# Transformer layer with delta-rule and windowed attention, gated merge and feed-forward

A Trainium2 kernel in Tile, and a series of changes to it. Each change is traced through the code, then its result is given.

The kernel walks a sequence of 2048 tokens in blocks of 512 and computes, per block, normalisation, four delta-rule heads, windowed attention, a gated merge and a feed-forward part. Operands of most large products are split into a high and a low `F32R` part, so that three matmuls stand for one; later blocks form nearly all up-projections from seven half-size products instead of eight. `drive` interleaves a dense generator with side generators by an estimated clock, and the tensor engine keeps the order in which the matmuls are issued. Most working tiles share the 60 slots of tag `u`, raw weights use tag `wraw`, split weights tag `whl`, and prepared weights are parked in tiles of the pool `kp`. Tile derives the waits between engines and DMAs from the accesses to each tile.

## The inputs

The reference program's inputs, by name, type and shape:

~~~text
x: float32 [1, 2048, 1024]
attn_norm: float32 [1, 1024]
w_in: float32 [1, 1024, 4872]
dn_conv: float32 [1, 4, 1536]
dn_a_log: float32 [1, 4]
dn_dt_bias: float32 [1, 4]
dn_out_norm: float32 [1, 128]
swa_q_norm: float32 [1, 64]
swa_k_norm: float32 [1, 64]
swa_sinks: float32 [1, 8]
rel_bias: float32 [32, 8]
w_branch_dn: float32 [1, 512, 1024]
w_branch_swa: float32 [1, 512, 1024]
w_out: float32 [1, 1024, 1024]
ffn_norm: float32 [1, 1024]
w_gate: float32 [1, 1024, 2816]
w_up: float32 [1, 1024, 2816]
w_down: float32 [1, 2816, 1024]
~~~

## The kernel

This version passes the check below. Parts that the changes do not touch are left out, as marked.

~~~python
from contextlib import ExitStack
import numpy as np
import concourse.bass as bass
import concourse.tile as tile
from concourse import mybir
from concourse._compat import with_exitstack
F32 = mybir.dt.float32
F32R = mybir.dt.float32r
I32 = mybir.dt.int32
AF = mybir.ActivationFunctionType
ALU = mybir.AluOpType
AX = mybir.AxisListType
P = 128
S = 2048
D = 1024
KT = D // P
TB = 512
NT = TB // P
NB = S // TB
NH = 4
NQ = 8
DH = 64
DFF = 2816
NF = DFF // P
FSPLIT = (4, 4, 4, 4, 6)
NU = 60
ND = 6
WR = 6
WB = 6
PLAIN = 2
BUSY = 12
READS = 600
PSUB = 2
LANES = 2
GATES_AT = 2
PRIO = 300
HOP = 220
SLACK = 30
EPS = 1e-6
NEG = -1e30
C_ID, C_SL, C_U, C_BS, C_M16, C_M32, C_BLK = range(7)
C_I16 = 7 * P
NCST = 7 * P + 16
PARS = (KT, KT, 48, 1, 2, 2 * NH, NQ)
KEYS = (
    [("dn", h, ty) for h in range(NH) for ty in range(4)] + [("sq", u) for u in range(4)]
    + [("g", m, a) for m in range(KT) for a in range(2)] + [("br", a, j) for a in range(2) for j in range(KT // 2)]
    + [("wo", hf, u) for hf in range(2) for u in range(4)]
    + [("up", f, a) for f in range(NF) for a in range(2)]
    + [("down", part, hf, u) for part in range(len(FSPLIT)) for hf in range(2) for u in range(FSPLIT[part] // 2)])
UNITS = {k: i for i, k in enumerate(KEYS)}
class Estimate:
    def __init__(self):
        self.now = 0.0
        self.done = 0.0
        self.free = {}
        self.ready = {}
        self.banks = {}
        self.seq = 0
    def bank(self):
        return min(self.banks.values())[1] + HOP if len(self.banks) == 8 else 0.0
    def note(self, eng, name, args, kw):
        aps = [(k, a) for k, a in list(enumerate(args)) + list(kw.items()) if hasattr(a, "tensor")]
        outs = [a for k, a in aps if k in ("out", "accum_out", 0) and (k or "out" not in kw)]
        ins = [a for k, a in aps if not any(a is o for o in outs)]
        n = max(int(np.prod([d[1] for d in list(a.ap)[1:]])) for _, a in aps)
        start = max([self.now, self.free.get(eng, 0.0)] + [self.ready.get(a.tensor.name, 0.0) + HOP for a in ins])
        if eng == "tensor":
            n = int(np.prod([d[1] for d in list(outs[0].ap)[1:]]))
            f32 = any(a.dtype == F32 for a in ins)
            end = start + max(n / 2.4 * (1 if not f32 else 2 if name == "transpose" else 4), 107 if f32 or n > 64 else 53)
            self.now = end
        else:
# ... lines 74 to 85 left out
    def __init__(self, obj, est, name=None):
        self.obj, self.est, self.name = obj, est, name
    def __getattr__(self, k):
        f = getattr(self.obj, k)
        if self.name is None:
            return Noted(f, self.est, k) if k in ("vector", "scalar", "gpsimd", "tensor") else f
        if k == "dma_start":
            return f
        def call(*args, **kw):
            r = f(*args, **kw)
            self.est.note(self.name, k, args, kw)
            return r
        return call
class Emitter:
    def __init__(self, ctx, tc, ins, out, nblocks):
# ... lines 101 to 105 left out
        pool = lambda name, bufs, **kw: ctx.enter_context(tc.tile_pool(name=name, bufs=bufs, **kw))
# ... lines 107 to 120 left out
    def u(self, shape, dt=F32, name="u"):
        return self.up.tile([P] + list(shape), dt, name=name, tag="u")
    def d(self, shape, dt=F32, name="d"):
        return self.dp.tile([P] + list(shape), dt, name=name, tag="d")
    def pair(self, name):
        return [self.u([TB], F32R, name=name) for _ in range(2)]
    def tiny(self, shape, name, bufs=2):
        return self.tp.tile([P] + list(shape), F32, name=name, tag=name, bufs=bufs)
    def acc(self):
        return self.pacc.tile([P, TB], F32, name="acc", tag="acc")
    def aux(self):
        return self.pacc.tile([P, TB], F32, name="aux", tag="acc")
    def load_raw(self, src, n=TB):
        raw = self.wp.tile([P, 528], F32, name="wraw", tag="wraw", bufs=WR)
        self.raw.sync.dma_start(out=raw[:, :n], in_=src)
        return raw[:, :n]
    def either(self):
        self.nsub += 1
        return self.raw.gpsimd if self.block and self.nsub % PSUB else self.raw.vector
    def split_raw(self, r, n=TB):
        t = self.wp.tile([P, 2, 528], F32R, name="whl", tag="whl", bufs=WB)
        hi, lo = t[:, 0, :n], t[:, 1, :n]
        self.raw.scalar.activation(hi, r, AF.Copy)
        self.either().tensor_tensor(out=lo, in0=r, in1=hi, op=ALU.subtract)
        return t
    def keep(self, t, shape):
        d = self.kp.tile([P] + shape, F32, name="wk", tag="wk%d" % self.nkept)
        self.nkept += 1
        self.unstored.append((d, t))
        return d
    def store_kept(self):
        for d, t in self.unstored:
            self.raw.sync.dma_start(out=d, in_=t)
        self.unstored = []
    def load_kept(self, d, n=TB):
        t = self.wp.tile([P, 2, 528], F32R, name="whl", tag="whl", bufs=WB)
        self.raw.sync.dma_start(out=t[:, :, :n].bitcast(F32), in_=d)
        return t
    def weights(self, key, a):
        n = (a * 264 if key[0] == "skv" else 1024) // 2
        h = a // 2
        src = self.w_skv[key[1]] if key[0] == "skv" else self.w_all[UNITS[key]]
        hl = []
        if key in self.kept:
            self.store_kept()
            ts = [self.load_kept(d, n) for d in self.kept[key]]
        else:
            raws = [self.load_raw(src[:, j * n:(j + 1) * n], n) for j in range(2)]
            self.store_kept()
            ts = [self.split_raw(r, n) for r in raws]
            if self.nblocks > 1:
                self.kept[key] = [self.keep(t[:, :, :n].bitcast(F32), [2, n]) for t in ts]
        for t in ts:
            hl.append([t[:, e, :n].rearrange("p (a m) -> p a m", a=h) for e in range(2)])
        return lambda k: (hl[k // h][0][:, k % h], hl[k // h][1][:, k % h])
    def quad(self, keys, m, h):
        return self.w_all[UNITS[keys[m]]][:, h * TB:(h + 1) * TB]
    def four(self, keys, ready):
        v, gp = self.raw.vector, self.raw.gpsimd
        got = {n: self.load_raw(self.quad(keys, m, h))
               for n, m, h in (("A11", 0, 0), ("A12", 0, 1), ("A21", 1, 0), ("A22", 1, 1))}
        self.store_kept()
        kept = self.kept[keys] = {}
        def group(m):
            hl = []
            for h in range(2):
                n = "A%d%d" % (m + 1, h + 1)
                t = self.split_raw(got[n])
                if n in ready:
                    kept[n] = self.keep(t[:, :, :TB].bitcast(F32), [2, TB])
                hl.append([t[:, e, :TB].rearrange("p (a m) -> p a m", a=4) for e in range(2)])
            return lambda k: (hl[k // 4][0][:, k % 4], hl[k // 4][1][:, k % 4])
        def sums():
            for n, x, y, op, eng in (("S1", "A21", "A22", ALU.add, v), ("S2", "S1", "A11", ALU.subtract, v),
                                     ("S3", "A11", "A21", ALU.subtract, gp), ("S4", "A12", "S2", ALU.subtract, gp)):
                got[n] = self.u([TB], name="ws")
                eng.tensor_tensor(out=got[n], in0=got[x], in1=got[y], op=op)
                kept[n] = self.keep(got[n], [TB])
        return group, sums
    def seven(self, keys):
        own = {"A11": (0, 0), "A12": (0, 1), "A22": (1, 1)}
        self.store_kept()
        def of(name):
            kept = self.kept[keys].get(name)
            if name in own and kept is not None:
                t = self.load_kept(kept)
            else:
                t = self.split_raw(self.load_raw(self.quad(keys, *own[name]) if name in own else kept))
            return [t[:, e, :TB].rearrange("p (a m) -> p a m", a=4) for e in range(2)]
        return of
    def product(self, ps, w, H, operand, start=True):
        mm = self.nc.tensor.matmul
        for k in range(4):
            hi, lo = H[k][operand]
            for i, (l, r) in enumerate(((w[0], hi), (w[0], lo), (w[1], hi))):
                mm(ps, l[:, k], r, start=start and k == 0 and i == 0, stop=k == 3 and i == 2, skip_group_check=not start)
            yield 0
    def mm3(self, ps, lh, ll, rh, rl, first, last):
        mm = self.nc.tensor.matmul
        mm(ps, lh, rh, start=first, stop=False)
        mm(ps, lh, rl, start=False, stop=False)
        mm(ps, ll, rh, start=False, stop=last)
    def chan_gemm(self, ps, w, acts, k0=0):
        n = len(acts)
        for k, a in enumerate(acts):
            self.mm3(ps, *w(k0 + k), a[0], a[1], k == 0, k == n - 1)
            yield 0
    def tok_mm(self, ps, a, ts, wk, first, last):
        mm = self.nc.tensor.matmul
        mm(ps, a[0][:, ts], wk[0], start=first, stop=False)
        mm(ps, a[1][:, ts], wk[0], start=False, stop=False)
        mm(ps, a[0][:, ts], wk[1], start=False, stop=last)
    def spawn(self, gen):
        self.sides.append([gen, self.est.now])
    def drive(self, dense):
        est = self.est
        est.now = 0.0
        while True:
            side = next((x for x in self.sides if x[1] <= est.now), None)
            if side is not None and est.bank() > est.now:
                side = None
            if side is None and dense is not None:
                step = next(dense, 1)
                if step == 1:
                    dense = None
                elif callable(step):
                    while not step():
                        self.side_step(min(self.sides, key=lambda x: x[1]))
                continue
            if side is None:
                if not self.sides:
                    return
                side = min(self.sides, key=lambda x: x[1])
            self.side_step(side)
    def side_step(self, side):
        est = self.est
        est.now = max(est.now, side[1], est.bank())
        est.done = 0.0
        with self.tc.high_priority(PRIO):
            step = next(side[0], self)
        if step is self:
            self.sides.remove(side)
        elif isinstance(step, (int, float)):
            side[1] = est.now + step
        else:
            side[1] = (est.done if step is None else max(est.ready[t.tensor.name] for t in step)) + HOP + SLACK
    def rsqrt(self, y, x, t):
        v = self.nc.vector
        yi, xi = y.bitcast(I32), x.bitcast(I32)
        v.tensor_scalar(out=yi, in0=xi, scalar1=1, scalar2=None, op0=ALU.logical_shift_right)
        v.tensor_scalar(out=yi, in0=yi, scalar1=-1.0, scalar2=float(0x5F3759DF), op0=ALU.mult, op1=ALU.add)
        for _ in range(3):
            v.tensor_tensor(out=t, in0=y, in1=y, op=ALU.mult)
            v.scalar_tensor_tensor(out=t, in0=t, scalar=-0.5, in1=x, op0=ALU.mult, op1=ALU.mult)
            v.scalar_tensor_tensor(out=y, in0=t, scalar=1.5, in1=y, op0=ALU.add, op1=ALU.mult)
    def setup(self):
        nc, cp = self.nc, self.cp
        self.x0 = [self.load_tile(t, (nc.sync, nc.scalar)[t % 2]) for t in range(NT)]
        self.c = cp.tile([P, NCST + sum(PARS)], F32, name="cst_sb")
        nc.sync.dma_start(out=self.c, in_=self.cst)
        self.ccar = cp.tile([P, 12, 3], F32, name="ccar")
        nc.vector.memset(self.ccar, 0.0)
        self.state = cp.tile([P, NH, P], F32, name="state")
        nc.vector.memset(self.state, 0.0)
        cm = lambda i: self.c[:, i * P:(i + 1) * P]
        self.ident = cm(C_ID)
        self.sl, self.um, self.bs = cm(C_SL), cm(C_U), cm(C_BS)
        self.mlev = [cm(C_M16), cm(C_M32)]
        self.i16 = self.c[:, C_I16:C_I16 + 16]
        self.blk = cp.tile([P, P], F32R, name="blk")
        self.slr = cp.tile([P, P], F32R, name="slr")
        pars = [self.c[:, NCST + sum(PARS[:i]):NCST + sum(PARS[:i + 1])] for i in range(len(PARS))]
        self.g1, self.g2, cw, self.og, self.qkg, hp, self.snk = pars
        self.cw = cw.rearrange("p (c j) -> p c j", j=4)
        self.hp = hp.rearrange("p (a h) -> p a h", a=2)
        self.qg = cp.tile([P, 1], F32, name="qg")
        self.nea = cp.tile([P, NH], F32, name="nea")
        self.kcar = cp.tile([P, 2, 2, P], F32R, name="kcar")
        self.vcar = cp.tile([P, P], F32, name="vcar")
        self.bias = cp.tile([P, NQ, 2 * P], F32, name="bias")
    def derived(self):
        nc = self.nc
        nc.scalar.activation(self.blk, self.c[:, C_BLK * P:(C_BLK + 1) * P], AF.Copy)
        nc.scalar.activation(self.slr, self.sl, AF.Copy)
        nc.vector.tensor_scalar(out=self.og, in0=self.og, scalar1=0.5, scalar2=None, op0=ALU.mult)
        nc.vector.scalar_tensor_tensor(out=self.qg, in0=self.qkg[:, 0:1], scalar=DH ** -0.5,
                                       in1=self.qkg[:, 1:2], op0=ALU.mult, op1=ALU.mult)
        nc.scalar.activation(self.nea, self.hp[:, 0], AF.Exp)
        nc.vector.tensor_scalar(out=self.nea, in0=self.nea, scalar1=-1.0, scalar2=None, op0=ALU.mult)
    def band_bias(self):
# ... lines 311 to 318 left out
        yield 12000
        ps = self.aux()
        nc.tensor.matmul(ps[0:8, 0:384], rb[0:33, :], oh[0:33, :], start=True, stop=True)
        tab = self.u([384], name="tab")
        nc.vector.tensor_copy(out=tab[0:8, :], in_=ps[0:8, 0:384])
        kept = self.kp.tile([8, 384], F32, name="kept", tag="kept")
# ... lines 325 to 337 left out
    def norm_stats(self, xs, xns, nm):
        nc, v = self.nc, self.nc.vector
        st = self.tiny([4, NT], nm)
        for t in range(NT):
            for hf in range(2):
                jk = self.u([TB], name="jk")
                nc.scalar.activation(jk, xs[t][hf], AF.Square, accum_out=st[:, hf, t:t + 1])
        v.tensor_tensor(out=st[:, 0], in0=st[:, 0], in1=st[:, 1], op=ALU.add)
        v.tensor_scalar(out=st[:, 0], in0=st[:, 0], scalar1=1.0 / D, scalar2=EPS, op0=ALU.mult, op1=ALU.add)
        self.rsqrt(st[:, 1], st[:, 0], st[:, 2])
        for hf in range(2):
            for t in range(NT):
                v.tensor_scalar(out=xns[t][hf], in0=xs[t][hf], scalar1=st[:, 1, t:t + 1], scalar2=None, op0=ALU.mult)
# ... lines 351 to 370 left out
    def norm_T(self, xns, gain, hs):
        nc = self.nc
        for k in range(KT):
            ps = self.aux()
            for t in range(NT):
                nc.tensor.transpose(ps[:, t * P:(t + 1) * P], xns[t][k // 4][:, (k % 4) * P:(k % 4 + 1) * P], self.ident)
            h = self.pair("h")
            g = gain[:, k:k + 1]
            nc.scalar.activation(h[0], ps, AF.Copy, scale=g)
            nc.vector.scalar_tensor_tensor(out=h[1], in0=ps, scalar=g, in1=h[0], op0=ALU.mult, op1=ALU.subtract)
            hs.append(h)
            yield 0
    def norm_S(self, xns, gain, H, hs):
# ... lines 384 to 401 left out
        def split(src, eng):
            hi, lo = [self.u([2, 256], F32R, name="hb") for _ in range(2)]
            nc.scalar.activation(hi, src, AF.Copy)
            eng.tensor_tensor(out=lo, in0=src, in1=hi, op=ALU.subtract)
            return hi, lo
# ... lines 407 to 411 left out
        for k in range(4):
# ... lines 413 to 417 left out
            ta, tb = [self.u([2, 256], name="hs") for _ in range(2)]
            gp.tensor_tensor(out=ta[:, 0], in0=b12, in1=b11, op=ALU.subtract)
            gp.tensor_tensor(out=ta[:, 1], in0=b22, in1=ta[:, 0], op=ALU.subtract)
            v.tensor_tensor(out=tb[:, 0], in0=b22, in1=b12, op=ALU.subtract)
            v.tensor_tensor(out=tb[:, 1], in0=b21, in1=ta[:, 1], op=ALU.subtract)
            if hs is None:
                one = self.u([2, 256], F32R, name="hb")
                nc.scalar.activation(one[:, 0], b11, AF.Copy)
# ... lines 426 to 428 left out
            else:
                o = {"B11": tuple(e[:, 0:256] for e in hl[k])}
                two = [e.rearrange("p (a n) -> p a n", a=2) for e in hl[k + 4]]
            for names, (hi, lo) in ((("B21", "B22"), two), (("T1", "T2"), split(ta, v)), (("T3", "T4"), split(tb, gp))):
                for i, n in enumerate(names):
                    o[n] = (hi[:, i], lo[:, i])
            H.append(o)
            yield 0
    def load_tile(self, t, eng):
        xt = [self.u([TB], name="x") for _ in range(2)]
        for hf in range(2):
            eng.dma_start(out=xt[hf], in_=self.x[t * P:(t + 1) * P, hf * TB:(hf + 1) * TB])
        return xt
    def load_x(self, b, xs, wait):
        for t in range(NT):
            xs.append(self.load_tile(b * NT + t, self.nc.scalar))
            yield wait
    def norm1(self, b, hs):
        xs = [] if b else self.x0
        if b:
            yield from self.load_x(b, xs, 2500)
        if b:
            self.norm_stats(xs, xs, "st1")
        else:
            self.norm_first(xs)
        yield
        yield from self.norm_T(xs, self.g1, hs)
        yield
        if not b:
            self.derived()
    def norm2(self, b, x1, H, hs):
        xns = [[self.u([TB], name="xn") for _ in range(2)] for _ in range(NT)]
        self.norm_stats(x1, xns, "st2")
        yield
        if b == 0:
            yield from self.norm_T(xns, self.g2, hs)
        else:
            yield from self.norm_S(xns, self.g2, H, hs if b + 1 == self.nblocks else None)
        yield
    def skv(self, b, hs):
        nc, v = self.nc, self.nc.vector
        r = type("R", (), {})()
        r.ready = r.scales = False
        accs = [self.acc() for _ in range(NT)]
        for half in range(2):
            w = self.weights(("skv", half), 4)
            for j in range(2):
                for t in range(NT):
                    for k in range(2 * j, 2 * j + 2):
                        self.tok_mm(accs[t][:, 0:264], hs[half * 4 + k], slice(t * P, (t + 1) * P), w(k),
                                    half == 0 and k == 0, half == 1 and k == 3)
                        yield 0
        self.kvn = r
        self.spawn(self.skv_post(r, accs))
        yield 0
    def skv_post(self, r, accs):
# ... lines 485 to 500 left out
        for a in range(2):
            kn = self.u([NT, 2, DH], name="kn")
            rs = st[:, 1].rearrange("p (t a) -> p t a", a=2)[:, :, a].unsqueeze(2).broadcast_to([P, NT, DH])
            for d in range(2):
                v.tensor_tensor(out=kn[:, :, d], in0=kr[:, :, a], in1=rs, op=ALU.mult)
# ... lines 506 to 553 left out
        gs = self.tp.tile([P, 2, NH, NT], F32R, name="gs", tag="gs")
# ... lines 555 to 559 left out
    def sq(self, b, hs):
# ... lines 561 to 571 left out
        yield 0
    def swa(self, b, kv, accs, ys):
        nc, v, gp = self.nc, self.nc.vector, self.nc.gpsimd
        qt = [self.u([NQ, DH], name="qr") for _ in range(NT)]
# ... lines 576 to 596 left out
    def swa_tile(self, b, t, kv, qn, ys):
# ... lines 598 to 613 left out
        for a in range(2):
            st = self.tiny([4, 4], "ast", bufs=4)
            sts.append(st)
            for e in range(2):
                ps = self.aux().rearrange("p (h k) -> p h k", h=2)
                L = self.u([2, 2 * P], name="L")
# ... lines 620 to 637 left out
            for h in range(4):
                L = Ls[a][h % 2][:, h // 2, cs]
# ... lines 640 to 645 left out
            for h in range(4):
                L = Ls[a][h % 2][:, h // 2, P:]
# ... lines 648 to 673 left out
        yield 0
    def keys(self, b, kv, t, a):
        if t:
            ks = slice((t - 1) * P, (t + 1) * P)
            return [(slice(0, 2 * P), kv.kth[a][:, ks], kv.ktl[a][:, ks])]
        own = (slice(P, 2 * P), kv.kth[a][:, 0:P], kv.ktl[a][:, 0:P])
        return ([(slice(0, P), self.kcar[:, 0, a], self.kcar[:, 1, a])] if b else []) + [own]
    def dn_proj(self, hs, hd):
        r = type("R", (), {})()
        self.dn[hd] = r
        r.st = self.tiny([10, NT], "dst", bufs=6)
        r.s2, r.gz, r.ready = [], None, False
        for ty in range(3):
            w = self.weights(("dn", hd, ty), 8)
            ps = self.acc()
            yield from self.chan_gemm(ps, w, hs)
            self.spawn(self.dn_post(r, hd, ty, ps))
            yield 0
    def dn_post(self, r, hd, ty, ps):
        nc, v, gp = self.nc, self.nc.vector, self.nc.gpsimd
        ch = hd * 3 + ty
# ... lines 695 to 718 left out
        if ty == 1:
# ... lines 720 to 724 left out
            v.tensor_tensor(out=t2, in0=y2, in1=y2, op=ALU.mult)
            v.tensor_tensor(out=st[:, 1], in0=st[:, 7], in1=self.kv.beta[:, hd], op=ALU.mult)
            v.tensor_tensor(out=st[:, 5], in0=st[:, 1], in1=self.kv.eg[:, 1, hd], op=ALU.mult)
            v.tensor_scalar(out=st[:, 0], in0=st[:, 6], scalar1=1.0 / (P * P), scalar2=None, op0=ALU.mult)
            v.tensor_scalar(out=st[:, 2], in0=st[:, 2], scalar1=P ** -0.5, scalar2=None, op0=ALU.mult)
            r.kd = self.u([NT, P], name="kd")
            v.tensor_tensor(out=r.kd, in0=pv, in1=st[:, 5].unsqueeze(2).broadcast_to([P, NT, P]), op=ALU.mult)
        if ty == 2:
            r.vb = self.u([NT, P], name="vb")
            v.tensor_tensor(out=r.vb, in0=pv, in1=st[:, 4].unsqueeze(2).broadcast_to([P, NT, P]), op=ALU.mult)
            r.ready = True
        yield 0
    def dn_z(self, hs, hd):
        nc, v = self.nc, self.nc.vector
        w = self.weights(("dn", hd, 3), 8)
        ps = self.acc()
        yield from self.chan_gemm(ps, w, hs)
        gz = self.u([TB], name="gz")
        nc.scalar.activation(gz, ps, AF.Tanh, scale=0.5)
        v.scalar_tensor_tensor(out=gz, in0=gz, scalar=1.0, in1=ps, op0=ALU.add, op1=ALU.mult)
        self.dn[hd].gz = gz
    def dn_cores(self, dn, ys, lane):
        for hd in range(lane, NH, LANES):
            while hd not in dn or not dn[hd].ready:
                yield 500
            yield from self.dn_core(hd, dn[hd], ys)
    def dn_core(self, hd, r, ys):
        nc, v, gp = self.nc, self.nc.vector, self.nc.gpsimd
        st = r.st
        q2, k2 = r.s2
        eg = self.kv.eg[:, :, hd]
        bc4 = lambda m: m.unsqueeze(1).broadcast_to([P, NT, P])
        flat = lambda z: z.rearrange("p c n -> p (c n)")
        gu = [self.u([NT, P], F32R, name="gu") for _ in range(2)]
        for e in range(2):
            for c in range(NT):
                nc.scalar.activation(gu[e][:, c], self.um, AF.Copy, scale=self.kv.g[:, e, hd, c:c + 1].bitcast(F32))
        yield
        ps = self.aux()
        for e in range(2):
            nc.tensor.matmul(ps, self.slr, gu[e], start=e == 0, stop=e == 1)
        em = self.u([NT, P], name="em")
        nc.scalar.activation(flat(em), ps, AF.Exp)
        B = self.u([NT, P], name="B")
        QE = self.u([NT, P], name="QE")
        pss = [self.aux(), self.aux()]
        for ps, src in ((pss[0], k2), (pss[1], q2)):
            for c in range(NT):
                cs = slice(c * P, (c + 1) * P)
                nc.tensor.matmul(ps[:, cs], k2[:, cs], src[:, cs], start=True, stop=True)
        decayed = lambda dst, ps, c: v.scalar_tensor_tensor(
            out=dst[:, c], in0=ps[:, c * P:(c + 1) * P], scalar=st[:, 1, c:c + 1], in1=em[:, c],
            op0=ALU.mult, op1=ALU.mult)
        for c in range(NT):
            decayed(B, pss[0], c)
        rr = self.tiny([NT, 16], "rr")
        tmp = self.tiny([NT, 15], "rtmp")
        v.tensor_copy(out=rr, in_=self.i16.unsqueeze(1).broadcast_to([P, NT, 16]))
        bm = self.u([NT, 8, 16], name="bm")
        v.tensor_tensor(out=bm.rearrange("p c a b -> p c (a b)"), in0=B, in1=bc4(self.bs), op=ALU.mult)
        bc = self.tiny([NT, 16], "bc")
        v.tensor_reduce(out=bc, in_=bm.rearrange("p c a b -> p c b a"), axis=AX.X, op=ALU.add)
        bch = self.tp.tile([P, 2, NT, 16], F32R, name="bch", tag="bch")
        v.tensor_copy(out=bch[:, 0], in_=bc)
        v.tensor_tensor(out=bch[:, 1], in0=bc, in1=bch[:, 0], op=ALU.subtract)
        be = []
        for q in range(2):
            e = self.bp.tile([P, NT, 15, 15], F32R, name="be", tag="be", bufs=2)
            v.tensor_tensor(out=e, in0=bch[:, q, :, 1:].unsqueeze(2).broadcast_to([P, NT, 15, 15]),
                                     in1=self.i16[:, 0:15].unsqueeze(1).unsqueeze(3).broadcast_to([P, NT, 15, 15]),
                                     op=ALU.mult)
            be.append(e)
        for c in range(NT):
            decayed(QE, pss[1], c)
        yield be
        gp.tensor_tensor(out=QE, in0=QE, in1=bc4(self.um), op=ALU.mult)
        bb = self.bp.tile([P, NT, 15, 15], F32, name="bb", tag="bb", bufs=1)
        for c2 in range(2):
            ps = self.aux()
            sl = slice(2 * c2, 2 * c2 + 2)
            for q in range(2):
                nc.tensor.matmul(ps[:, 0:450], self.blk, be[q][:, sl], start=q == 0, stop=q == 1)
            nc.scalar.activation(bb[:, sl].rearrange("p c a b -> p (c a b)"), ps[:, 0:450], AF.Copy)
        for k in range(15):
            n = 15 - k
            v.tensor_tensor(out=tmp[:, :, 0:n], in0=bb[:, :, k, k:], in1=rr[:, :, k:k + 1].broadcast_to([P, NT, n]),
                            op=ALU.mult)
            v.tensor_tensor(out=rr[:, :, k + 1:], in0=rr[:, :, k + 1:], in1=tmp[:, :, 0:n], op=ALU.subtract)
        R = self.u([NT, P], name="R")
        v.tensor_tensor(out=R.rearrange("p c (a b) -> p c a b", a=8),
                        in0=rr.unsqueeze(2).broadcast_to([P, NT, 8, 16]),
                        in1=self.blk.bitcast(F32).rearrange("p (a b) -> p a b", a=8).unsqueeze(1).broadcast_to([P, NT, 8, 16]),
                        op=ALU.mult)
        bls = []
        for lev in range(2):
            bl = self.u([NT, P], name="bl")
            v.tensor_tensor(out=bl, in0=B, in1=bc4(self.mlev[lev]), op=ALU.mult)
            bls.append(bl)
        yield [R]
        for lev in range(2):
            ps = self.aux()
            for c in range(NT):
                nc.tensor.transpose(ps[:, c * P:(c + 1) * P], R[:, c], self.ident)
            T = self.u([NT, P], name="T")
            nc.scalar.activation(flat(T), ps, AF.Copy)
            yield
            ps = self.aux()
            for c in range(NT):
                nc.tensor.matmul(ps[:, c * P:(c + 1) * P], bls[lev][:, c], T[:, c], start=True, stop=True)
            W = self.u([NT, P], name="W")
            nc.scalar.activation(flat(W), ps, AF.Copy)
            yield
            ps = self.aux()
            for c in range(NT):
                nc.tensor.matmul(ps[:, c * P:(c + 1) * P], W[:, c], R[:, c], start=True, stop=True)
            v.tensor_tensor(out=flat(R), in0=flat(R), in1=ps, op=ALU.subtract)
            yield
        h0, h1 = slice(0, 64), slice(64, P)
        quarter = lambda: self.aux().rearrange("p (c n) -> p c n", c=NT)[:, :, 0:64]
        ps = quarter()
        for c in range(NT):
            nc.tensor.transpose(ps[h0, c], R[h0, c, h0], self.ident[h0, h0])
        T = self.u([NT, 64], name="T")
# ... lines 848 to 852 left out
        W = self.u([NT, 64], name="W")
# ... lines 854 to 856 left out
        for c in range(NT):
            nc.tensor.matmul(ps[h0, c], W[h1, c], R[h1, c, h1], start=True, stop=True)
        nc.scalar.activation(R[h0, :, h1], ps[h0], AF.Copy, scale=-1.0)
        yield
        O = self.u([NT, P], name="O")
        S_ = self.state[:, hd]
        for c in range(NT):
            cs = slice(c * P, (c + 1) * P)
            ps = self.aux().rearrange("p (a n) -> p a n", a=4)
            nc.tensor.matmul(ps[:, 0], k2[:, cs], S_, start=True, stop=True)
            nc.tensor.matmul(ps[:, 1], q2[:, cs], S_, start=True, stop=True)
# ... lines 868 to 873 left out
            w = self.tp.tile([P, P], F32, name="wv", tag="wv", bufs=4)
# ... lines 875 to 901 left out
    def gates(self, hs, m):
        nc = self.nc
        G = [self.u([TB], name="G") for _ in range(2)]
        for a in range(2):
            w = self.weights(("g", m, a), 8)
            ps = self.acc()
            yield from self.chan_gemm(ps, w, hs)
            nc.scalar.activation(G[a], ps, AF.Tanh, scale=0.5)
        self.G[m] = G
    def branch(self, ysw, m):
        G = self.G[m]
        if m % 2 == 0:
            self.wbr = self.weights(("br", 1, m // 2), 8)
        ps = self.acc()
        yield from self.chan_gemm(ps, self.wbr, ysw, k0=4 * (m % 2))
        self.nc.vector.scalar_tensor_tensor(out=G[1], in0=G[1], scalar=1.0, in1=ps, op0=ALU.add, op1=ALU.mult)
    def merge(self, ydn, m):
        nc, v = self.nc, self.nc.vector
        G = self.G.pop(m)
# ... lines 921 to 945 left out
    def ffn_up(self, b, H, hs, f):
        keys = (("up", f, 0), ("up", f, 1))
        if b == 0:
            group, sums = self.four(keys, ("A11", "A12", "A22") if f < BUSY else ("A11",))
        elif b + 1 == self.nblocks and f < PLAIN:
            group, sums = lambda m: self.raw_weights(keys[m]), lambda: None
        else:
            return self.ffn_seven(H, keys)
        return self.ffn_eight(hs, group, sums)
    def raw_weights(self, key):
        hl = [[t[:, e, :TB].rearrange("p (a m) -> p a m", a=4) for e in range(2)]
              for t in [self.split_raw(self.load_raw(self.w_all[UNITS[key]][:, h * TB:(h + 1) * TB])) for h in range(2)]]
        return lambda k: (hl[k // 4][0][:, k % 4], hl[k // 4][1][:, k % 4])
    def ffn_eight(self, hs, group, sums):
        nc, v = self.nc, self.nc.vector
# ... lines 961 to 964 left out
        th = self.u([TB], name="th")
        nc.scalar.activation(th, pg, AF.Tanh, scale=0.5)
        v.scalar_tensor_tensor(out=th, in0=th, scalar=1.0, in1=pg, op0=ALU.add, op1=ALU.mult)
        w = group(1)
# ... lines 969 to 973 left out
    def ffn_act(self, th):
        a = self.pair("a")
        self.nc.scalar.activation(a[0], th, AF.Copy, scale=0.5)
        self.nc.vector.scalar_tensor_tensor(out=a[1], in0=th, scalar=0.5, in1=a[0], op0=ALU.mult, op1=ALU.subtract)
        return a
    def ffn_seven(self, H, keys):
        nc, v, gp = self.nc, self.nc.vector, self.nc.gpsimd
        yield lambda: len(H) == 4
        w = self.seven(keys)
        half = (slice(0, 256), slice(256, 512))
        bank = lambda: self.acc()[:, 0:256]
        Y = bank()
        yield from self.product(Y, w("S2"), H, "T2")
        c = self.u([2, 256], name="pc")
        with self.tc.high_priority(READS):
            nc.scalar.activation(c[:, 1], Y, AF.Copy)
        G = bank()
        yield from self.product(G, w("A11"), H, "B11")
        with self.tc.high_priority(READS):
            nc.scalar.activation(c[:, 0], G, AF.Copy)
        U = self.u([2, 256], name="pu")
        gp.tensor_tensor(out=U[:, 0], in0=c[:, 0], in1=c[:, 1], op=ALU.add)
        Z = bank()
        yield from self.product(Z, w("S1"), H, "T1")
        yield from self.product(Y, w("S3"), H, "T3", start=False)
        with self.tc.high_priority(READS):
            v.tensor_tensor(out=U[:, 1], in0=c[:, 0], in1=Y, op=ALU.add)
        th = self.u([TB], name="th")
        up = self.u([TB], name="up")
        with self.tc.high_priority(READS):
            v.tensor_tensor(out=up[:, half[1]], in0=U[:, 1], in1=Z, op=ALU.add)
        yield from self.product(G, w("A12"), H, "B21", start=False)
        nc.scalar.activation(th[:, half[0]], G, AF.Tanh, scale=0.5)
        v.scalar_tensor_tensor(out=th[:, half[0]], in0=th[:, half[0]], scalar=1.0, in1=G, op0=ALU.add, op1=ALU.mult)
        yield from self.product(Y, w("A22"), H, "T4", start=False)
        v.tensor_tensor(out=up[:, half[0]], in0=c[:, 0], in1=Y, op=ALU.add)
        yield from self.product(Z, w("S4"), H, "B22", start=False)
        v.tensor_tensor(out=U[:, 0], in0=U[:, 0], in1=Z, op=ALU.add)
        nc.scalar.activation(th[:, half[1]], U[:, 0], AF.Tanh, scale=0.5)
        v.scalar_tensor_tensor(out=th[:, half[1]], in0=th[:, half[1]], scalar=1.0, in1=U[:, 0], op0=ALU.add, op1=ALU.mult)
        v.tensor_tensor(out=th, in0=th, in1=up, op=ALU.mult)
        return self.ffn_act(th)
    def split(self, f, name="sp"):
        hl = self.pair(name)
        self.nc.scalar.activation(hl[0], f, AF.Copy)
        self.nc.vector.tensor_tensor(out=hl[1], in0=f, in1=hl[0], op=ALU.subtract)
        return hl
    def window_start(self, b, hs):
        yield lambda: len(hs) == KT
        yield from self.skv(b, hs)
        yield from self.sq(b, hs)
        if b > 0:
            self.put = []
            self.aside = [lambda h=h: self.spill(h) for h in hs]
            hs.clear()
    def spill(self, h):
        self.put.append([])
        k = len(self.put)
        for e in range(2):
            d = self.kp.tile([P, TB], F32, name="hk", tag="hk%d_%d" % (k, e))
            self.raw.sync.dma_start(out=d, in_=h[e].bitcast(F32))
            self.put[-1].append(d)
    def refill(self, hs, ds):
        h = self.pair("h")
        for e in range(2):
            self.raw.sync.dma_start(out=h[e].bitcast(F32), in_=ds[e])
        hs.append(h)
    def one_aside(self, n=1):
        for _ in range(n):
            if self.aside:
                self.aside.pop(0)()
# ... lines 1045 to 1086 left out
    def program(self):
# ... lines 1088 to 1093 left out
        for b in range(self.nblocks):
# ... lines 1095 to 1099 left out
            yield lambda: len(x1) == NT
            def addx(half, t, ps):
                v.tensor_tensor(out=x1[t][half], in0=x1[t][half], in1=ps, op=ALU.add)
            yield from self.tok_gemm(("wo",), [self.mt.pop(m) for m in range(KT)], addx)
# ... lines 1104 to 1108 left out
            for part, nf in enumerate(FSPLIT):
# ... lines 1110 to 1115 left out
                if last and more:
                    h2.clear()
                    h4.clear()
                    self.aside = [lambda ds=ds: self.refill(hs, ds) for ds in self.put]
                def addf(half, t, ps):
                    addx(half, t, ps)
                    if last:
                        r = slice(b * TB + t * P, b * TB + (t + 1) * P)
                        nc.scalar.dma_start(out=self.out[r, half * TB:(half + 1) * TB], in_=x1[t][half])
                yield from self.tok_gemm(("down", part), acts, addf)
@with_exitstack
def layer(ctx: ExitStack, tc: tile.TileContext, ins, out, nblocks=NB):
    e = Emitter(ctx, tc, ins, out, nblocks)
    e.setup()
    with tc.manual_schedule(engines={mybir.EngineType.PE}):
        e.sides = []
        e.drive(e.program())
# ... lines 1133 to 1152 left out
def layout(inputs):
    g = {k: np.asarray(v) for k, v in inputs.items()}
    w = g["w_in"][0]
    def chan(mat, cols):
        return mat[:, cols].reshape(-1, P, len(cols)).transpose(1, 0, 2)
    def toks(mat, half, rows):
        m = mat[rows, half * 512:(half + 1) * 512]
        return m.reshape(-1, P, 512).transpose(1, 0, 2)
# ... lines 1161 to 1194 left out
_ORDER = ["x", "w_skv", "w_all", "cst", "flip", "onehot", "rel_bias"]
def kernel(**inputs):
# ... lines 1197 to 1202 left out
    for name in _ORDER:
        a = np.ascontiguousarray(host[name])
        arrays[f"in_{name}"] = a
        args[name] = nc.dram_tensor(f"in_{name}", a.shape, mybir.dt.from_np(a.dtype), kind="ExternalInput").ap()
    out = nc.dram_tensor("out_0", (S, D), F32, kind="ExternalOutput").ap()
# ... lines 1208 to 1212 left out
~~~

## The check

Each version is built for the chip and then run in the instruction-level simulator with its race detector on. The run must end, and the outputs must be finite and agree with the reference within bounds. A version can fail by a data race (a PSUM bank conflict among them), a semaphore race, a deadlock, NaN or inf, wrong values, a read of memory that it has not written, or a refusal by the build. The simulator fills memory that was never written with NaN and refuses most reads of bytes that still belong to an earlier tile. Tile gives a tile its slot at its first write; tiles of one tag take their slots in the order in which the code first writes them, while other ready work may be reordered; a deadlock over slots is found when the kernel is built.

## Change 1, to the kernel above

This one passes the check and is taken as given; some later changes start from it.

~~~diff
--- before.py
+++ after.py
@@ -757,14 +757,15 @@
         flat = lambda z: z.rearrange("p c n -> p (c n)")
         gu = [self.u([NT, P], F32R, name="gu") for _ in range(2)]
         for e in range(2):
-            for c in range(NT):
-                nc.scalar.activation(gu[e][:, c], self.um, AF.Copy, scale=self.kv.g[:, e, hd, c:c + 1].bitcast(F32))
+            gp.tensor_tensor(out=gu[e], in0=bc4(self.um),
+                             in1=self.kv.g[:, e, hd].unsqueeze(2).broadcast_to([P, NT, P]), op=ALU.mult)
         yield
         ps = self.aux()
         for e in range(2):
             nc.tensor.matmul(ps, self.slr, gu[e], start=e == 0, stop=e == 1)
         em = self.u([NT, P], name="em")
         nc.scalar.activation(flat(em), ps, AF.Exp)
+        gp.tensor_tensor(out=em, in0=em, in1=bc4(self.um), op=ALU.mult)
         B = self.u([NT, P], name="B")
         QE = self.u([NT, P], name="QE")
         pss = [self.aux(), self.aux()]
@@ -790,14 +791,18 @@
         be = []
         for q in range(2):
             e = self.bp.tile([P, NT, 15, 15], F32R, name="be", tag="be", bufs=2)
-            v.tensor_tensor(out=e, in0=bch[:, q, :, 1:].unsqueeze(2).broadcast_to([P, NT, 15, 15]),
+            (gp, v)[q].tensor_tensor(out=e, in0=bch[:, q, :, 1:].unsqueeze(2).broadcast_to([P, NT, 15, 15]),
                                      in1=self.i16[:, 0:15].unsqueeze(1).unsqueeze(3).broadcast_to([P, NT, 15, 15]),
                                      op=ALU.mult)
             be.append(e)
         for c in range(NT):
             decayed(QE, pss[1], c)
+        bls = []
+        for lev in range(2):
+            bl = self.u([NT, P], name="bl")
+            gp.tensor_tensor(out=bl, in0=B, in1=bc4(self.mlev[lev]), op=ALU.mult)
+            bls.append(bl)
         yield be
-        gp.tensor_tensor(out=QE, in0=QE, in1=bc4(self.um), op=ALU.mult)
         bb = self.bp.tile([P, NT, 15, 15], F32, name="bb", tag="bb", bufs=1)
         for c2 in range(2):
             ps = self.aux()
@@ -815,12 +820,7 @@
                         in0=rr.unsqueeze(2).broadcast_to([P, NT, 8, 16]),
                         in1=self.blk.bitcast(F32).rearrange("p (a b) -> p a b", a=8).unsqueeze(1).broadcast_to([P, NT, 8, 16]),
                         op=ALU.mult)
-        bls = []
-        for lev in range(2):
-            bl = self.u([NT, P], name="bl")
-            v.tensor_tensor(out=bl, in0=B, in1=bc4(self.mlev[lev]), op=ALU.mult)
-            bls.append(bl)
-        yield [R]
+        yield
         for lev in range(2):
             ps = self.aux()
             for c in range(NT):
~~~

## Change 2, to the kernel above

~~~diff
--- before.py
+++ after.py
@@ -180,17 +180,12 @@
         got = {n: self.load_raw(self.quad(keys, m, h))
                for n, m, h in (("A11", 0, 0), ("A12", 0, 1), ("A21", 1, 0), ("A22", 1, 1))}
         self.store_kept()
-        kept = self.kept[keys] = {}
         def group(m):
-            hl = []
-            for h in range(2):
-                n = "A%d%d" % (m + 1, h + 1)
-                t = self.split_raw(got[n])
-                if n in ready:
-                    kept[n] = self.keep(t[:, :, :TB].bitcast(F32), [2, TB])
-                hl.append([t[:, e, :TB].rearrange("p (a m) -> p a m", a=4) for e in range(2)])
+            hl = [[t[:, e, :TB].rearrange("p (a m) -> p a m", a=4) for e in range(2)]
+                  for t in [self.split_raw(got["A%d%d" % (m + 1, h + 1)]) for h in range(2)]]
             return lambda k: (hl[k // 4][0][:, k % 4], hl[k // 4][1][:, k % 4])
         def sums():
+            kept = self.kept[keys] = {}
             for n, x, y, op, eng in (("S1", "A21", "A22", ALU.add, v), ("S2", "S1", "A11", ALU.subtract, v),
                                      ("S3", "A11", "A21", ALU.subtract, gp), ("S4", "A12", "S2", ALU.subtract, gp)):
                 got[n] = self.u([TB], name="ws")
@@ -201,11 +196,7 @@
         own = {"A11": (0, 0), "A12": (0, 1), "A22": (1, 1)}
         self.store_kept()
         def of(name):
-            kept = self.kept[keys].get(name)
-            if name in own and kept is not None:
-                t = self.load_kept(kept)
-            else:
-                t = self.split_raw(self.load_raw(self.quad(keys, *own[name]) if name in own else kept))
+            t = self.split_raw(self.load_raw(self.quad(keys, *own[name]) if name in own else self.kept[keys][name]))
             return [t[:, e, :TB].rearrange("p (a m) -> p a m", a=4) for e in range(2)]
         return of
     def product(self, ps, w, H, operand, start=True):
@@ -275,9 +266,11 @@
             v.scalar_tensor_tensor(out=y, in0=t, scalar=1.5, in1=y, op0=ALU.add, op1=ALU.mult)
     def setup(self):
         nc, cp = self.nc, self.cp
-        self.x0 = [self.load_tile(t, (nc.sync, nc.scalar)[t % 2]) for t in range(NT)]
+        self.x0 = [self.load_tile(0, nc.sync)]
         self.c = cp.tile([P, NCST + sum(PARS)], F32, name="cst_sb")
         nc.sync.dma_start(out=self.c, in_=self.cst)
+        for t in range(1, NT):
+            self.x0.append(self.load_tile(t, nc.sync))
         self.ccar = cp.tile([P, 12, 3], F32, name="ccar")
         nc.vector.memset(self.ccar, 0.0)
         self.state = cp.tile([P, NH, P], F32, name="state")
~~~

The change keeps only the sums `S1` to `S4` from `four`, has `seven` reload and split every operand, and issues all `x0` loads on `nc.sync` with `self.c` after the first. Two things are to be checked: whether each `self.kept[keys]` entry that `of` reads is stored before its load, and whether the `wraw` and `whl` slots are released in time for the operands of `seven`.

`sums()` writes `S1` to `S4`, and each `self.keep(got[n], [TB])` appends a pair to `self.unstored` under a fresh tag `"wk%d"`. `ffn_up` takes `four` at `b == 0` and `seven` only in later blocks, and `seven` runs `self.store_kept()` before it returns `of`. The store into `d` therefore precedes every `load_raw` of that same `d` in the code, and Tile makes the load wait for the store. `A11`, `A12` and `A22` come from `self.quad`, an input, so they need no entry.

In `of`, `load_raw` takes one `wraw` slot, and its only readers are the two instructions of `split_raw`. The resulting `whl` tile is read by the 4 × 3 matmuls of `product`, and `yield from self.product(...)` ends before the next `w(...)` is called. In code order each of the seven operands thus needs one of 6 `wraw` and one of 6 `whl` slots, released by work that stands earlier. `four` holds 4 of 6 `wraw`, and its `whl` tiles no longer await a store. The `x0` tiles keep their order 0 to 3.

Verdict: it passes the check.

Result: the version passed the check.

## Change 3, on top of change 1

~~~diff
--- before.py
+++ after.py
@@ -23,15 +23,15 @@
 DFF = 2816
 NF = DFF // P
 FSPLIT = (4, 4, 4, 4, 6)
-NU = 60
+NU = 61
 ND = 6
-WR = 6
+WR = 5
 WB = 6
 PLAIN = 2
 BUSY = 12
 READS = 600
 PSUB = 2
-LANES = 2
+LANES = 3
 GATES_AT = 2
 PRIO = 300
 HOP = 220
@@ -456,9 +456,16 @@
         yield
         if not b:
             self.derived()
+    def keep_busy(self, n):
+        ps = self.aux()
+        r = self.kcar.rearrange("p a b c -> p (a b c)")
+        for i in range(n):
+            self.nc.tensor.matmul(ps, self.blk, r, start=i == 0, stop=i == n - 1)
     def norm2(self, b, x1, H, hs):
         xns = [[self.u([TB], name="xn") for _ in range(2)] for _ in range(NT)]
         self.norm_stats(x1, xns, "st2")
+        if b + 1 == self.nblocks:
+            self.keep_busy(24)
         yield
         if b == 0:
             yield from self.norm_T(xns, self.g2, hs)
@@ -757,15 +764,14 @@
         flat = lambda z: z.rearrange("p c n -> p (c n)")
         gu = [self.u([NT, P], F32R, name="gu") for _ in range(2)]
         for e in range(2):
-            gp.tensor_tensor(out=gu[e], in0=bc4(self.um),
-                             in1=self.kv.g[:, e, hd].unsqueeze(2).broadcast_to([P, NT, P]), op=ALU.mult)
+            for c in range(NT):
+                nc.scalar.activation(gu[e][:, c], self.um, AF.Copy, scale=self.kv.g[:, e, hd, c:c + 1].bitcast(F32))
         yield
         ps = self.aux()
         for e in range(2):
             nc.tensor.matmul(ps, self.slr, gu[e], start=e == 0, stop=e == 1)
         em = self.u([NT, P], name="em")
         nc.scalar.activation(flat(em), ps, AF.Exp)
-        gp.tensor_tensor(out=em, in0=em, in1=bc4(self.um), op=ALU.mult)
         B = self.u([NT, P], name="B")
         QE = self.u([NT, P], name="QE")
         pss = [self.aux(), self.aux()]
~~~

The change sets `NU` to 61, `WR` to 5 and `LANES` to 3, adds `keep_busy` to the last block's `norm2`, returns `gu` to `nc.scalar.activation`, and removes the `em` product with `um`. Two things are to be checked: whether the `u` and `be` slots suffice for three interleaved `dn_core` lanes, and whether `QE` is zero wherever `um` is zero when it is read.

`NU = 61` sizes tag `u`, and tag `be` has `bufs=2`, filled by one `dn_core` and read by the `self.blk` matmuls after `yield be`. Slots decide whether and when these instructions run; they do not set the numbers in `QE`. `keep_busy` writes an `aux` tile of its own and feeds nothing. The values are decided at the second place.

`nc.tensor.matmul(ps[:, cs], k2[:, cs], src[:, cs], ...)` with `q2` as `src` puts keys on rows and queries on columns for every pair of a 128-token chunk. `decayed(QE, pss[1], c)` multiplies that by `st[:, 1]` and `em`. In the version it starts from, zeros came from `em` times `bc4(self.um)`, and the product of `QE` with `um` was already gone. The diff deletes the `em` line.

In the printed lines of `dn_core`, `um` now enters only through `gu`, inside the exponent. `AF.Exp` of a sum whose terms are masked out is exp(0) = 1, so masked pairs keep their full product. `B` is still masked by `self.bs` and `self.mlev`; `QE` is not, and queries receive terms from excluded keys.

Verdict: it gives wrong values.

Result: the version gave wrong values.

~~~text
output 0 (1, 2048, 1024): relative error 1.031e+00 (under 2e-2 is asked for); farthest at (0, 873, 726): 426.2080078125 for -311.0018615722656
~~~

## Change 4, on top of change 1

~~~diff
--- before.py
+++ after.py
@@ -985,23 +985,19 @@
         Y = bank()
         yield from self.product(Y, w("S2"), H, "T2")
         c = self.u([2, 256], name="pc")
-        with self.tc.high_priority(READS):
-            nc.scalar.activation(c[:, 1], Y, AF.Copy)
+        nc.scalar.activation(c[:, 1], Y, AF.Copy)
         G = bank()
         yield from self.product(G, w("A11"), H, "B11")
-        with self.tc.high_priority(READS):
-            nc.scalar.activation(c[:, 0], G, AF.Copy)
+        nc.scalar.activation(c[:, 0], G, AF.Copy)
         U = self.u([2, 256], name="pu")
         gp.tensor_tensor(out=U[:, 0], in0=c[:, 0], in1=c[:, 1], op=ALU.add)
         Z = bank()
         yield from self.product(Z, w("S1"), H, "T1")
         yield from self.product(Y, w("S3"), H, "T3", start=False)
-        with self.tc.high_priority(READS):
-            v.tensor_tensor(out=U[:, 1], in0=c[:, 0], in1=Y, op=ALU.add)
+        v.tensor_tensor(out=U[:, 1], in0=c[:, 0], in1=Y, op=ALU.add)
         th = self.u([TB], name="th")
         up = self.u([TB], name="up")
-        with self.tc.high_priority(READS):
-            v.tensor_tensor(out=up[:, half[1]], in0=U[:, 1], in1=Z, op=ALU.add)
+        v.tensor_tensor(out=up[:, half[1]], in0=U[:, 1], in1=Z, op=ALU.add)
         yield from self.product(G, w("A12"), H, "B21", start=False)
         nc.scalar.activation(th[:, half[0]], G, AF.Tanh, scale=0.5)
         v.scalar_tensor_tensor(out=th[:, half[0]], in0=th[:, half[0]], scalar=1.0, in1=G, op0=ALU.add, op1=ALU.mult)
~~~

The change removes `high_priority(READS)` from four reads of `Y`, `G` and `Z` in `ffn_seven`, leaving the instructions themselves as they were. Two things are to be checked: whether each read of `Y`, `G` and `Z` still completes before the next `product` with `start=False` accumulates there, and whether the `acc` and `u` slots can still be released under the fixed order of the tensor engine.

`c[:, 1]` reads `Y` after the product with `S2`, and `c[:, 0]` reads `G` after that with `A11`. `U[:, 1]` reads `Y` after `S3`, and `up[:, half[1]]` reads `Z` after `S1`. The next matmuls into those banks, for `S3`, `A12`, `A22` and `S4`, each stand later in the code. Tile records each as a write after a read and makes the matmul wait, whatever the priority. The Trainium skill's PSUM page allows a synchronised read inside an accumulation group and says only TensorE changes the written bits, so `start=False` still adds.

`high_priority` ranks instructions that are ready; it moves no first write past another of its tag and no matmul past another, and `self.est.note` receives no priority, so `drive` interleaves the same steps. A first write waits for its data, for its turn within its tag and for a slot that the accesses to an earlier tile release; a matmul also waits for its turn on the tensor engine. These conditions follow from the code and are the same in both versions. Running one ready instruction before another takes none of them away from a third, because the slots of a tag are given out in a fixed order. So if one order of the ready work reaches the end, every order does, and the version it starts from builds.

Verdict: it passes the check.

Result: the version passed the check.
